# A change to a kernel

A Trainium2 kernel in raw Bass. Each change is traced through the code before it is run; then its result is given, and at the end why.

## The inputs

From the reference program:

~~~python
D_MODEL = 2048
BATCH = 1
SEQ = 256
DEPTH = 1
CHUNK = 64
EPS = 1e-6
M_HEADS = 4
M_DV = 256
M_DQK = 128
M_WIDTH = M_HEADS * M_DV
M_QK_WIDTH = M_HEADS * M_DQK
C_WIDTH = 1024
C_GROUPS = 8
C_KERNEL = 3
D_FF = 5504
F_KERNEL = 3
SPLIT_SIZES = (M_QK_WIDTH, M_QK_WIDTH, M_WIDTH, M_WIDTH, M_HEADS, M_HEADS,
               C_WIDTH, C_WIDTH, C_WIDTH, D_MODEL, D_MODEL)
IN_WIDTH = sum(SPLIT_SIZES)
F_GATE_OFFSET = 2 * M_QK_WIDTH + 2 * M_WIDTH + M_HEADS
N_META = 16
POOL_WIDTH = D_MODEL
POOL_WINDOWS = (2, 4, 8, 16)
POOL_GROUPS = len(POOL_WINDOWS)
POOL_GROUP_DIM = POOL_WIDTH // POOL_GROUPS
LRU_WIDTH = D_MODEL
LRU_HEAD_DIM = 256
LRU_HEADS = LRU_WIDTH // LRU_HEAD_DIM
CONV_WIDTH = 4
LRU_C = 8.0
D_FF_2 = 4 * D_MODEL
NORM_EPS = 1e-6
IN_SPLITS = (POOL_WIDTH,
             POOL_WIDTH + LRU_WIDTH,
             POOL_WIDTH + 2 * LRU_WIDTH,
             POOL_WIDTH + 2 * LRU_WIDTH + D_MODEL)
IN_COLS = POOL_WIDTH + 2 * LRU_WIDTH + 2 * D_MODEL
def setup_inputs(seed=0):
    out = dict(first_inputs(seed))
    for name, value in second_inputs(seed + 1).items():
        if name != "x":
            out[name + "_2"] = value
    return out
def setup_inputs(seed=0):
    import zlib
    import numpy as np
    out = dict(_drawn_inputs(seed))
    spreads = {}
    factors = {'mlstm_head_g': 8.0,
     'norm_ffn_g': 3.693,
     'ffn_conv_b': 3.738,
     'norm1_g_2': 5.058,
     'pool_scale_2': 18.8,
     'conv_b_2': 12.913,
     'gate_a_b_2': 200.0,
     'gate_x_b_2': 200.0,
     'norm2_g_2': 14.487,
     'final_g_2': 22.031}
    for name, (base, spread) in spreads.items():
        noise = np.random.default_rng([zlib.crc32(name.encode()), seed]).standard_normal(out[name].shape)
        drawn = base * np.exp(spread * noise) if base else spread * noise
        out[name] = __import__('jax').numpy.asarray(drawn.astype(out[name].dtype))
    for name, factor in factors.items():
        out[name] = (out[name] * factor).astype(out[name].dtype)
    return out
~~~

## The kernel

This version passes the check below. Parts that the changes do not touch are left out, as marked.

~~~python
import concourse.bass as bass
from concourse import mybir
from contextlib import ExitStack
F32 = mybir.dt.float32
F32R = mybir.dt.float32r
ALU = mybir.AluOpType
ACT = mybir.ActivationFunctionType
AX = mybir.AxisListType
ds = bass.ds
P = 128
D = 2048
T = 256
NT = D // P
META = 16
TM = META + T
GW = 4
CK = 4
NC = GW * P
HALF = CK // 2 * NC
RAW = 4
SLOTS = 4
AHEAD = 3
HEADS, DQK, DV = 4, 128, 256
GATE_COL = 3072
FF_TILES = 43
FF2_TILES = 64
LRU_TILES = NT
EPS = 1e-6
NEG = -1e30
class Phase:
    def __init__(self, name, groups, chunks, unroll=False):
        self.name, self.groups, self.chunks, self.unroll = name, groups, chunks, unroll
        self.bodies = groups // 2
# ... lines 34 to 47 left out
        ph = Phase(name, groups, chunks, name in unrolled)
        ph.g0, ph.c0 = g, c
# ... lines 50 to 54 left out
STAGES = [
# ... lines 56 to 62 left out
COLUMN = {}
# ... lines 64 to 68 left out
def build(nc, a, out):
    PH, GROUPS, CHUNKS = plan()
    ctx = ExitStack()
    with ctx:
        def sb(name, shape, dt=F32, stack=ctx):
            return stack.enter_context(nc.sbuf_tensor(name, shape, dt))
        sems = {}
        def sem(name):
            if name not in sems:
                sems[name] = ctx.enter_context(nc.semaphore(name))
            return sems[name]
# ... lines 80 to 93 left out
        work = sb("work", [P, 8752])
# ... lines 95 to 97 left out
        psum = ctx.enter_context(nc.psum_tensor("psum", [P, 8, 512], F32))
        def view(t, at, *shape):
            n = 1
            for s in shape:
                n *= s
            v = t[:, at:at + n]
            if len(shape) == 2:
                v = v.rearrange("p (a b) -> p a b", b=shape[1])
            return v
        def col(name, i=0):
            return cols[:, COLUMN[name][0] + i:COLUMN[name][0] + i + 1]
        def dcol(name, i):
            return cols[:, ds(COLUMN[name][0] + i, 1)]
        ysum = view(work, 4112, GW, T)
# ... lines 112 to 114 left out
        my = view(misc, 0, GW, T)
        ms = view(misc, 1024, GW, T)
# ... lines 117 to 145 left out
        lam = [sb(f"lam_{j}", [P, NT]) for j in range(4)]
        mask = work[:, 8336:8336 + T]
        onecol = sb("onecol", [P, HEADS, HEADS])
        chunk_loaded = [sem(f"chunk_loaded_{r}") for r in range(RAW)]
        hi_ready, lo_ready, half_used = sem("hi_ready"), sem("lo_ready"), sem("half_used")
        low_copied, psum_freed = sem("low_copied"), sem("psum_freed")
        C_GATES = PH["lru_gates"].c0
        NO_LOW = ("lru_in", "pool_in", "lru_gates")
        n = 0
        for ph in PH.values():
            ph.lc0 = n
            if ph.name not in NO_LOW:
                n += ph.groups
        def loaded_value(c4, gates):
            return 16 * (c4 + 1) + (16 if gates else 0)
        def by_tiles(w):
            return w.rearrange("(k p) n -> p k n", p=P)
# ... lines 163 to 170 left out
        SOURCE = {
# ... lines 172 to 180 left out
        UP_FIRST = {"up_0": 0, "up_1": 16, "up_2": 32, "up_3": 40}
        block = ctx.enter_context(nc.Block())
        def HB(ph):
            return int(4 * ph.chunks)
        def chunk_value(ph, i, loc):
            if isinstance(i, int):
                half = 2 * ph.c0 + HB(ph) * i + loc
                return 16 * (half // 2 // RAW + 1) + (16 if half // 2 >= C_GATES else 0)
            first = ph.c0 // RAW + (HB(ph) // 2 // RAW) * i
            return 16 * (first + loc // 2 // RAW + 1) + (16 if ph.c0 >= C_GATES else 0)
        def last_of_all(ph, i, loc):
            return 2 * ph.c0 + HB(ph) * i + loc >= 2 * CHUNKS
        final_phase = PH["mlp2_3"]
        def half_number(ph, i, loc):
            return 2 * ph.c0 + HB(ph) * i + loc if isinstance(i, int) else loc
        def loop(eng, ph, body):
            if ph.unroll or ph is final_phase:
                for i in range(ph.bodies):
                    body(i)
            else:
                with eng.Fori(0, ph.bodies) as i:
                    body(i)
        STAGE_DMAS = sum(len(r) for r in STAGES)
        @block.sync
        def _(sp):
            sp.dma_start(x_nat, a["x"][0].rearrange("(t p) n -> p t n", p=P)).then_inc(sem("x_loaded"), 16)
            def load(c, c_slot, dst_cols, src):
                if not (isinstance(c, int) and c < RAW):
                    sp.wait_ge(lo_ready, 2 * c - 2 * RAW + 2)
                kt, n = src.shape[1], src.shape[2]
                dst = raw[:, c_slot % RAW, :].rearrange("p (k n) -> p k n", n=dst_cols)[:, 0:kt, 0:n]
                sp.dma_start(dst, src).then_inc(chunk_loaded[c_slot % RAW], 16)
            def load_group(ph, body, i, s):
                nch = ph.chunks
                per_body = 2 * nch
                if ph.name.startswith("up"):
                    tiles = 3 if ph.name == "up_3" else GW
                    first = UP_FIRST[ph.name] * P + s * FF_TILES * P
                    w, k0, c_first = W_up, 0, first
                    column, n = c_first + i * NC, tiles * P
                else:
                    w, k0, c_first = SOURCE[ph.name]
                    column, n = c_first + (2 * i + s) * NC, NC
                for j in range(nch):
                    kt = min(CK, w.shape[1] - k0 - CK * j)
                    cl = s * nch + j
                    load(ph.c0 + per_body * i + cl, cl + (body * per_body if ph.unroll else 0), NC,
                         w[:, k0 + CK * j:k0 + CK * j + kt, ds(column, n)])
            for ph in PH.values():
                if ph.name == "lru_gates":
                    for q in range(4):
                        sp.wait_ge(lo_ready, 2 * (ph.c0 + q) - 2 * RAW + 2)
                        for s, w in enumerate((W_ga, W_gx)):
                            sp.dma_start(raw[:, q, s * HALF:(s + 1) * HALF].rearrange("p (k n) -> p k n", n=256),
                                         w[:, 4 * q:4 * q + 4, :]).then_inc(chunk_loaded[q], 16)
                elif ph.name == "pool_mix":
                    for g in range(4):
                        load(ph.c0 + g, g, NC, W_pool[g])
                elif ph.unroll or ph.name == "qkvo":
                    for i in range(ph.bodies):
                        for s in range(2):
                            load_group(ph, i, i, s)
                else:
                    with sp.Fori(0, ph.bodies) as i:
                        for s in range(2):
                            load_group(ph, 0, i, s)
            for t in range(2):
                sp.wait_ge(sem("out_copied"), 4 * t + 4)
                sp.dma_start(out[0, t * P:(t + 1) * P, :], out_nat[:, t, :]).then_inc(sem("out_stored"), 16)
            sp.wait_ge(sem("out_stored"), 32)
        @block.gpsimd
        def _(pool):
            pool.memset(ident[:, :], 0.0).then_inc(sem("const_cleared"), 1)
            pool.memset(mask, 0.0).then_inc(sem("const_cleared"), 1)
            pool.memset(onecol[:, :, :], 0.0).then_inc(sem("const_cleared"), 1)
            pool.memset(ones[:, :], 1.0).then_inc(sem("ones_ready"), 1)
            pool.memset(eps[:, :], EPS).then_inc(sem("ones_ready"), 1)
            pool.wait_ge(sem("const_cleared"), 3)
            pool.affine_select(out=ident[:, :], in_=ident[:, :], compare_op=ALU.not_equal, fill=1.0,
                               base=0, pattern=[[-1, P]], channel_multiplier=1).then_inc(sem("consts_ready"), 1)
            pool.affine_select(out=mask, in_=mask, compare_op=ALU.is_ge, fill=NEG,
                               base=0, pattern=[[1, T]], channel_multiplier=-1).then_inc(sem("consts_ready"), 1)
            pool.affine_select(out=onecol[:, :, :], in_=onecol[:, :, :], compare_op=ALU.not_equal, fill=1.0,
                               base=0, pattern=[[1, HEADS], [-1, HEADS]], channel_multiplier=0).then_inc(sem("consts_ready"), 1)
        @block.tensor
        def _(pe):
            mm = nc.tensor.matmul
            def spread_row(hd):
                return ident[0:HEADS, hd:hd + 1].to_broadcast([HEADS, P])
            pe.wait_ge(sem("consts_ready"), 3)
            pe.wait_ge(sem("stage_loaded"), STAGE_DMAS * 16)
            for s, rows in enumerate(STAGES):
                nr = sum(n for _, n in rows)
                last = nc.tensor.transpose(psum[:, 4 + s // 4, (s % 4) * P:(s % 4) * P + nr],
# ... lines 275 to 291 left out
            def norm_total(n):
                pe.wait_ge(sem("squares_summed"), 4 * n + 4)
                for q in range(4):
                    last = mm(psum[:, 0, 0:T], ones[:, 0:P], part[:, q, :], start=(q == 0), stop=(q == 3))
                last.then_inc(sem("norm_total"), 1)
            def group(ph, i, s, body, rhs, kts, tiles=GW, waits=()):
                g = ph.g0 + 2 * i + s
                pe.wait_ge(psum_freed, g + 1)
                nh = int(2 * ph.chunks)
                for k in range(nh):
                    if k % 2 == 0 and k // 2 < len(waits):
                        pe.wait_ge(*waits[k // 2])
                    hl = s * nh + k + (body * 2 * nh)
                    pe.wait_ge(lo_ready, 2 * ph.c0 + (2 * nh) * i + s * nh + k + 1)
                    hi = whi[:, hl % SLOTS, :].rearrange("p (k n) -> p k n", n=NC)
                    lo = wlo[:, hl % SLOTS, :].rearrange("p (k n) -> p k n", n=NC)
# ... lines 308 to 343 left out
            def run(name, rhs, kts=NT, tiles=(GW, GW), waits=()):
                ph = PH[name]
                if ph.unroll:
                    for i in range(ph.bodies):
                        for s in range(2):
                            group(ph, i, s, i, rhs, kts, tiles[s], waits)
                else:
                    with pe.Fori(0, ph.bodies) as i:
                        for s in range(2):
                            group(ph, i, s, 0, rhs, kts, tiles[s], waits)
            def from_hn(kt):
                return hn[:, kt, META:META + 2 * T]
            def norm_waits(n):
                return [(sem("norm_split"), 4 * n + q + 1) for q in range(4)]
# ... lines 358 to 384 left out
            def score(hd):
                if hd == 0:
                    pe.wait_ge(sem("z_made"), 1)
                if hd >= 2:
                    pe.wait_ge(sem("st_made"), hd - 1)
                o = psum[:, 6 + hd % 2, :]
                mm(o[:, 0:T], qkvo[:, 4 + hd, 0:P], qkvo[:, hd, :], start=True, stop=True)
                mm(o[:, T:T + P], qkvo[:, 4 + hd, P:T], qkvo[:, hd, P:T], start=True, stop=True)\
                    .then_inc(sem("scores_made"), 1)
            def squares_of(hd):
                pe.wait_ge(sem("num_squared"), hd + 1)
                for v in range(2):
                    last = mm(psum[0:HEADS, 5, 0:T], onecol[:, hd, :], num_sq[hd % 2][:, v, :],
                              start=(hd == 0 and v == 0), stop=(hd == HEADS - 1 and v == 1))
                last.then_inc(sem("squares_used"), 1)
# ... lines 400 to 425 left out
            run("mix_gate", from_hn)
            run("branch_m", lambda kt: act[:, kt, :], kts=8, waits=[(sem("hm_split"), 1), (sem("hm_split"), 2)])
            run("branch_c", lambda kt: act[:, 8 + kt, :], kts=8, waits=[(sem("conv_split"), 1), (sem("conv_split"), 2)])
            run("out1", from_hn, waits=[(sem("merged_split"), q + 1) for q in range(4)])
            norm_total(1)
            from_act = lambda kt: act[:, kt, :]
            run("up_0", from_hn, waits=norm_waits(1))
            run("down_0", from_act, waits=[(sem("ff_split"), q + 1) for q in range(4)])
            run("up_1", from_hn)
            run("down_1", from_act, waits=[(sem("ff_split"), q + 5) for q in range(4)])
            run("up_2", from_hn)
            run("up_3", from_hn, tiles=(3, 3))
            run("down_2", from_act, kts=11, waits=[(sem("ff_split"), q + 9) for q in range(3)])
            norm_total(2)
            norm_total(3)
            for q in range(4):
                pe.wait_ge(sem("norm_split"), 4 * 2 + q + 1)
            pe.wait_ge(sem("lo2_made"), 5)
            for name in ("lru_in", "pool_in"):
# ... lines 445 to 454 left out
            for q in range(4):
                pe.wait_ge(sem("xc_split"), q + 1)
                xq = xc_parts[q % 2]
                for s in range(2):
                    g = ph.g0 + 2 * q + s
                    pe.wait_ge(psum_freed, g + 1)
                    H = 2 * ph.c0 + 2 * q + s
# ... lines 462 to 464 left out
                    for m in range(GW):
                        o = psum[:, 4 * s + m, 0:TM]
                        w = slice(m % 2 * P, (m % 2 + 1) * P)
                        for k in range(2):
# ... lines 469 to 471 left out
                            last = mm(o, lo[:, m // 2, k, w], xq[:, kt, 0:TM], start=False, stop=(k == 1))
                    last.then_inc(half_used, 1)
            run("gelu", from_hn)
            ph = PH["pool_mix"]
            for i in range(2):
                for s in range(2):
                    g4 = 2 * i + s
                    group(ph, i, s, i, lambda kt: act[:, 4 * g4 + kt, :], 4, waits=[(sem("pool_split"), g4 + 1)])
            run("pool_gate", from_hn)
            run("lru_gate", from_hn)
            run("out2", from_act, waits=[(sem("merged2_split"), q + 1) for q in range(4)])
            norm_total(4)
            for q in range(4):
                run(f"mlp1_{q}", from_hn, waits=norm_waits(3) if q == 0 else ())
                run(f"mlp2_{q}", from_act, waits=[(sem("mlp_split"), 4 * q + j + 1) for j in range(4)])
            norm_total(5)
            for t in range(2):
                for q in range(4):
                    pe.wait_ge(sem("final_made"), q + 1)
                    for f in range(4):
                        last = nc.tensor.transpose(psum[:, 4 * t + q, f * P:(f + 1) * P],
# ... lines 493 to 495 left out
        def _(ac):
            A = nc.scalar.activation
            def rows(src, r):
                return src.rearrange("(r p) -> r p", p=P)[0:r, :]
# ... lines 500 to 522 left out
                .then_inc(sem("gate_b_loaded"), 16)
            def split(ph, i, loc):
                hc = 2 * ph.c0 + HB(ph) * i + loc
                n = half_number(ph, i, loc)
                ac.wait_ge(chunk_loaded[n // 2 % RAW], chunk_value(ph, i, loc))
                if not (isinstance(hc, int) and hc < SLOTS):
                    ac.wait_ge(half_used, hc - SLOTS + 1)
                A(whi[:, n % SLOTS, :], raw[:, n // 2 % RAW, n % 2 * HALF:(n % 2 + 1) * HALF], ACT.Copy)\
                    .then_inc(hi_ready, 1)
            def splits(ph, i, s):
                n = HB(ph) // 2
                for k in range(n):
                    loc = AHEAD + s * n + k
                    if not isinstance(i, int) or not last_of_all(ph, i, loc):
                        split(ph, i, loc)
            def low(ph, i, s, bias=None, tiles=GW):
                ac.wait_ge(half_used, HB(ph) * i + 2 * ph.c0 + (s + 1) * (HB(ph) // 2))
                ac.wait_ge(psum_freed, ph.g0 + 2 * i + s + 2)
                if bias is None:
                    A(lowc[:, 0:tiles, :], psum[:, 4 * s:4 * s + tiles, T:2 * T], ACT.Copy).then_inc(low_copied, 1)
                else:
                    for m in range(tiles):
                        last = A(lowc[:, m, :], psum[:, 4 * s + m, T:2 * T], ACT.Identity,
                                 bias=dcol(bias[0], bias[1] + GW * (2 * i + s) + m))
                    last.then_inc(low_copied, 1)
            def run(name, bias=None, tiles=GW, after=None, wide=False):
                ph = PH[name]
                def body(i):
                    for s in range(2):
                        splits(ph, i, s)
                        if not wide:
                            low(ph, i, s, bias, tiles)
                        if after:
                            after(ph, i, s)
                loop(ac, ph, body)
            def square(n, q):
                if n or q:
                    ac.wait_ge(sem("squares_summed"), 4 * n + q)
                A(squares, h[:, 4 * q:4 * q + 4, :], ACT.Square).then_inc(sem("squared"), 1)
            def norm(n, split_at=None):
                ac.wait_ge(sem("norm_total"), n + 1)
                A(rstd[:, :], psum[:, 0, 0:T], ACT.Sqrt, bias=eps[:, 0:1], scale=1.0 / D).then_inc(sem("norm_root"), 1)
                if split_at is not None:
                    for q in range(4):
                        ac.wait_ge(sem("norm_made"), 4 * split_at + q + 1)
                        A(hn[:, 4 * q:4 * q + 4, META:META + T], normed[q % 2], ACT.Copy).then_inc(sem("norm_hi"), 1)
# ... lines 569 to 627 left out
            def mix_sigmoid(ph, i, s):
                ac.wait_ge(psum_freed, ph.g0 + 2 * i + s + 3)
                t = mix_gate[:, ds(GW * (2 * i + s), GW), :]
                A(t, t, ACT.Sigmoid).then_inc(sem("mix_gate_ready"), 1)
            run("mix_gate", bias=("b_in_b", 24), after=mix_sigmoid)
            run("branch_m")
            def merged_high(ph, i, s):
                g = 2 * i + s
                ac.wait_ge(sem("merged"), g + 1)
                A(hn[:, ds(GW * g, GW), META:META + T], mix_gate[:, ds(GW * g, GW), :], ACT.Copy)\
                    .then_inc(sem("merged_hi"), 1)
            run("branch_c", after=merged_high)
            def squares_after(base, n):
                def f(ph, i, s):
                    g = 2 * i + s
                    ac.wait_ge(sem("h_added"), base + g + 1)
                    ac.wait_ge(sem("squares_summed"), 4 * n + g)
                    A(squares, h[:, ds(GW * g, GW), :], ACT.Square).then_inc(sem("squared"), 1)
                return f
            run("out1", after=squares_after(0, 1))
            norm(1, 1)
            def up_after(first, base, tiles=GW):
                def f(ph, i, s):
                    b = base + i
                    ac.wait_ge(psum_freed, ph.g0 + 2 * i + s + 3)
                    for m in range(tiles):
                        t = s * FF_TILES + first + GW * i + m
                        last = A(up_conv[s][:, m, :], up_pad[s][:, m, 2:2 + T], ACT.Identity,
                                 bias=dcol("ffn_conv_b", t), scale=dcol("ffn_w2", t))
                    last.then_inc(sem("ff_tap"), 1)
                    if s == 0:
                        ac.wait_ge(sem("ff_conv"), 2 * b + 1)
                        A(ysum[:, 0:tiles, :], up_conv[0][:, 0:tiles, :], ACT.Sigmoid).then_inc(sem("ff_sigmoid"), 1)
                    else:
                        ac.wait_ge(sem("ff_made"), b + 1)
                        A(act[:, ds(first % 16 + GW * i, tiles), 0:T], normed[0][:, 0:tiles, :], ACT.Copy)\
                            .then_inc(sem("ff_hi"), 1)
# ... lines 665 to 678 left out
            for f in range(NT):
                if f == 0:
                    ac.wait_ge(psum_freed, PH["pool_in"].g0 + 2)
                A(xc[:, f, :], lru_pad[:, f, 3:3 + TM], ACT.Identity,
                  bias=col("conv_b_2", f), scale=col("conv_w_2", 3 * NT + f)).then_inc(sem("lru_tap"), 1)
            def xc_high(q):
                ac.wait_ge(sem("xc_made"), 4 * q + 4)
                if q >= 2:
                    ac.wait_ge(half_used, 2 * PH["lru_gates"].c0 + 2 * (q - 2) + 2)
                A(xc_parts[q % 2][:, :, 0:TM], xc[:, 4 * q:4 * q + 4, :], ACT.Copy).then_inc(sem("xc_hi"), 1)
            xc_high(0)
            xc_high(1)
            run("pool_in", wide=True)
            ph = PH["lru_gates"]
            for q in range(4):
                for s in range(2):
                    splits(ph, q, s)
                for s, (dst, bias) in enumerate(((z_q, "gate_a_b_2"), (i_q, "gate_x_b_2"))):
                    ac.wait_ge(half_used, 2 * ph.c0 + 2 * q + s + 1)
                    if q:
                        ac.wait_ge(sem("lru_scanned"), q)
                    for m in range(GW):
                        last = A(dst[:, m, :], psum[:, 4 * s + m, 0:TM], ACT.Sigmoid, bias=col(bias, 4 * q + m))
                    last.then_inc(sem("gate_sigmoid"), 1)
                ac.wait_ge(sem("log_a_made"), q + 1)
# ... lines 704 to 712 left out
            def gelu(ph, i, s):
                g = 2 * i + s
                ac.wait_ge(psum_freed, ph.g0 + g + 3)
                A(ms, my, ACT.Square).then_inc(sem("gelu_square"), 1)
                ac.wait_ge(sem("gelu_inner"), 2 * g + 2)
                A(ms, ms, ACT.Sigmoid, scale=1.5957691216057308).then_inc(sem("gelu_sigmoid"), 1)
            run("gelu", after=gelu)
            run("pool_mix")
            def gate_sig(name):
                def f(ph, i, s):
                    ac.wait_ge(psum_freed, ph.g0 + 2 * i + s + 3)
                    A(ms, my, ACT.Sigmoid).then_inc(sem(name), 1)
                return f
            def lru_after(ph, i, s):
                g = 2 * i + s
                gate_sig("lru_gate_sigmoid")(ph, i, s)
                ac.wait_ge(sem("merged2"), g + 1)
                A(act[:, ds(GW * g, GW), 0:T], pool_v[:, ds(GW * g, GW), META:TM], ACT.Copy).then_inc(sem("merged2_hi"), 1)
# ... lines 731 to 733 left out
            norm(4, 3)
            def mlp_high(base):
                def f(ph, i, s):
                    g = 2 * i + s
                    ac.wait_ge(sem("mlp_made"), base + g + 1)
                    A(act[:, ds(GW * g, GW), 0:T], normed[0], ACT.Copy).then_inc(sem("mlp_hi"), 1)
                return f
# ... lines 741 to 745 left out
                for q in range(4):
                    ac.wait_ge(sem("out_turned"), 4 * t + q + 1)
                    A(out_nat[:, t, q * 512:(q + 1) * 512], psum[:, 4 * t + q, :], ACT.Copy).then_inc(sem("out_copied"), 1)
        @block.vector
        def _(ve):
            V = nc.vector
            chain = [0]
            def link(ins):
                chain[0] += 1
                ins.then_inc(sem("vector_chain"), 1)
                ve.wait_ge(sem("vector_chain"), chain[0])
            def split(ph, i, loc):
                n = half_number(ph, i, loc)
                ve.wait_ge(hi_ready, 2 * ph.c0 + HB(ph) * i + loc + 1)
                V.tensor_tensor(wlo[:, n % SLOTS, :], raw[:, n // 2 % RAW, n % 2 * HALF:(n % 2 + 1) * HALF],
                                whi[:, n % SLOTS, :].bitcast(F32), ALU.subtract).then_inc(lo_ready, 1)
            def splits(ph, i, s):
                n = HB(ph) // 2
                for k in range(n):
                    loc = AHEAD + s * n + k
                    if not isinstance(i, int) or not last_of_all(ph, i, loc):
                        split(ph, i, loc)
            def total(ph, i, s, dst, tiles=GW, unused=None):
                if unused is not None:
                    ve.wait_ge(*unused)
                ve.wait_ge(low_copied, ph.lc0 + 2 * i + s + 1)
                V.tensor_tensor(dst, psum[:, 4 * s:4 * s + tiles, 0:T], lowc[:, 0:tiles, :], ALU.add)\
                    .then_inc(psum_freed, 1)
            def totalled(ph, i, s):
                ve.wait_ge(psum_freed, ph.g0 + 2 * i + s + 3)
            def run(name, evac):
                ph = PH[name]
                def body(i):
                    for s in range(2):
                        splits(ph, i, s)
                        evac(ph, i, s)
                loop(ve, ph, body)
            def reduce_quarter(n, g):
                ve.wait_ge(sem("squared"), 4 * n + g + 1)
                V.tensor_reduce(part[:, ds(g, 1), :].rearrange("p o t -> p (o t)"), squares.rearrange("p k t -> p t k"),
                                AX.X, ALU.add).then_inc(sem("squares_summed"), 1)
            def low_of(dst, src, high, done):
                V.tensor_tensor(dst, src, high.bitcast(F32), ALU.subtract).then_inc(done, 1)
            H_ADDED = {1: 4, 2: 16, 4: 20, 5: 36}
            def norm(n, g_name, split_at=None, in_place=None, wide=False):
                ve.wait_ge(sem("norm_root"), n + 1)
                if n in H_ADDED:
                    ve.wait_ge(sem("h_added"), H_ADDED[n])
                if n == 0:
                    ve.sem_inc(psum_freed, 1)
                link(V.reciprocal(rstd[:, :], rstd[:, :]))
                if split_at is None:
                    for q in range(4):
                        for m in range(GW):
                            t = h[:, 4 * q + m, :]
                            last = V.scalar_tensor_tensor(t, t, col(g_name, 4 * q + m), rstd[:, :], ALU.mult, ALU.mult)
                        last.then_inc(in_place, 1)
                    return
                def make(q):
                    if q >= 2:
                        ve.wait_ge(sem("norm_split"), 4 * split_at + q - 1)
                        if n == 0:
                            ve.wait_ge(sem("if_used"), q - 1)
                    for m in range(GW):
                        last = V.scalar_tensor_tensor(normed[q % 2][:, m, :], h[:, 4 * q + m, :],
                                                      col(g_name, 4 * q + m), rstd[:, :], ALU.mult, ALU.mult)
                    last.then_inc(sem("norm_made"), 1)
                make(0)
                for q in range(4):
                    if q + 1 < 4:
                        make(q + 1)
                    ve.wait_ge(sem("norm_hi"), 4 * split_at + q + 1)
                    high = hn[:, 4 * q:4 * q + 4, META:META + T]
                    if wide:
                        low_of(lo2[:, 4 * q:4 * q + 4, META:TM], normed[q % 2], high, sem("lo2_made"))
                    low_of(hn[:, 4 * q:4 * q + 4, META + T:META + 2 * T], normed[q % 2], high, sem("norm_split"))
# ... lines 822 to 941 left out
                low_of(act[:, 8 + 4 * q:12 + 4 * q, T:2 * T], conv_in[:, 8 + 4 * q:12 + 4 * q, :],
                       act[:, 8 + 4 * q:12 + 4 * q, 0:T], sem("conv_split"))
            ve.wait_ge(sem("conv_split"), 2)
            run("mix_gate", lambda ph, i, s: total(ph, i, s, mix_gate[:, ds(GW * (2 * i + s), GW), :]))
            def branch_m(ph, i, s):
                g = 2 * i + s
                total(ph, i, s, my, unused=(sem("mixed_m"), g))
                totalled(ph, i, s)
                ve.wait_ge(sem("mix_gate_ready"), 8)
                t = mix_gate[:, ds(GW * g, GW), :]
                V.tensor_tensor(t, t, my, ALU.mult).then_inc(sem("mixed_m"), 1)
            run("branch_m", branch_m)
            def branch_c(ph, i, s):
                g = 2 * i + s
                ve.wait_ge(sem("mixed_m"), 4)
                total(ph, i, s, my, unused=(sem("merged"), g))
                totalled(ph, i, s)
                V.tensor_tensor(ms, mix_gate[:, ds(GW * g + NT, GW), :], my, ALU.mult).then_inc(sem("mixed_c"), 1)
                ve.wait_ge(sem("mixed_c"), g + 1)
                t = mix_gate[:, ds(GW * g, GW), :]
                V.tensor_tensor(t, t, ms, ALU.add).then_inc(sem("merged"), 1)
                ve.wait_ge(sem("merged_hi"), g + 1)
                low_of(hn[:, ds(GW * g, GW), META + T:META + 2 * T], t, hn[:, ds(GW * g, GW), META:META + T],
                       sem("merged_split"))
            run("branch_c", branch_c)
            def residual(base, n=None):
                def f(ph, i, s):
                    g = 2 * i + s
                    total(ph, i, s, ysum, unused=(sem("h_added"), base + g))
                    totalled(ph, i, s)
                    t = h[:, ds(GW * g, GW), :]
                    V.tensor_tensor(t, t, ysum, ALU.add).then_inc(sem("h_added"), 1)
                    if n is not None:
                        reduce_quarter(n, g)
                return f
            run("out1", residual(0, 1))
            norm(1, "norm_ffn_g", split_at=1)
            for s in range(2):
                V.memset(up_pad[s][:, :, 0:2], 0.0).then_inc(sem("up_cleared"), 1)
            ve.wait_ge(sem("up_cleared"), 2)
            def up(first, base, tiles=GW):
                def f(ph, i, s):
                    b = base + i
                    total(ph, i, s, up_pad[s][:, 0:tiles, 2:2 + T], tiles)
                    totalled(ph, i, s)
                    ve.wait_ge(sem("ff_tap"), 2 * b + s + 1)
                    for k in (1, 0):
                        for m in range(tiles):
                            t = s * FF_TILES + first + GW * i + m
                            last = V.scalar_tensor_tensor(up_conv[s][:, m, :], up_pad[s][:, m, k:k + T],
                                                          dcol(f"ffn_w{k}", t), up_conv[s][:, m, :], ALU.mult, ALU.add)
                        if k:
                            last.then_inc(sem("ff_conv_step"), 1)
                            ve.wait_ge(sem("ff_conv_step"), 2 * b + s + 1)
                    last.then_inc(sem("ff_conv"), 1)
                    if s == 0:
                        return
                    ve.wait_ge(sem("ff_conv"), 2 * b + 2)
                    ve.wait_ge(sem("ff_sigmoid"), b + 1)
                    V.tensor_tensor(ysum[:, 0:tiles, :], up_conv[0][:, 0:tiles, :], ysum[:, 0:tiles, :], ALU.mult)\
                        .then_inc(sem("ff_silu"), 1)
                    ve.wait_ge(sem("ff_silu"), b + 1)
                    ve.wait_ge(sem("ff_split"), b)
                    V.tensor_tensor(normed[0][:, 0:tiles, :], ysum[:, 0:tiles, :], up_conv[1][:, 0:tiles, :], ALU.mult)\
                        .then_inc(sem("ff_made"), 1)
                    ve.wait_ge(sem("ff_hi"), b + 1)
                    dst = act[:, ds(first % 16 + GW * i, tiles), :]
                    low_of(dst[:, :, T:2 * T], normed[0][:, 0:tiles, :], dst[:, :, 0:T], sem("ff_split"))
                return f
# ... lines 1011 to 1021 left out
            ve.wait_ge(sem("block_out"), 4)
            norm(3, "norm1_g_2", split_at=2, wide=True)
            V.memset(lru_pad[:, :, 0:3], 0.0).then_inc(sem("lru_cleared"), 1)
            def copy_wide(dst):
                def f(ph, i, s):
                    g = 2 * i + s
                    ve.wait_ge(half_used, 2 * ph.c0 + HB(ph) * i + (s + 1) * (HB(ph) // 2))
                    V.tensor_copy(dst(g), psum[:, 4 * s:4 * s + 4, 0:TM]).then_inc(psum_freed, 1)
                return f
            run("lru_in", copy_wide(lambda g: lru_pad[:, ds(GW * g, GW), 3:3 + TM]))
            totalled(PH["lru_in"], 1, 1)
            ve.wait_ge(sem("lru_cleared"), 1)
            for q in range(4):
# ... lines 1035 to 1044 left out
            def xc_low(q):
                ve.wait_ge(sem("xc_hi"), q + 1)
                x = xc_parts[q % 2]
                low_of(x[:, :, TM:2 * TM], xc[:, 4 * q:4 * q + 4, :], x[:, :, 0:TM], sem("xc_split"))
# ... lines 1049 to 1098 left out
                V.scalar_tensor_tensor(v[:, :, META:TM], src[:, :, META:TM], 1.0 / w, v[:, :, META:TM],
                                       ALU.mult, ALU.subtract).then_inc(sem("pool_diff"), 1)
                ve.wait_ge(sem("pool_hi"), g + 1)
                low_of(act[:, 4 * g:4 * g + 4, T:2 * T], v[:, :, META:TM], act[:, 4 * g:4 * g + 4, 0:T], sem("pool_split"))
            def gelu(ph, i, s):
                g = 2 * i + s
                total(ph, i, s, my, unused=(sem("lru_out"), g))
                totalled(ph, i, s)
                ve.wait_ge(sem("gelu_square"), g + 1)
                V.tensor_scalar(ms, ms, 0.044715, 1.0, ALU.mult, ALU.add).then_inc(sem("gelu_inner"), 1)
                ve.wait_ge(sem("gelu_inner"), 2 * g + 1)
                V.tensor_tensor(ms, ms, my, ALU.mult).then_inc(sem("gelu_inner"), 1)
                ve.wait_ge(sem("gelu_sigmoid"), g + 1)
                V.tensor_tensor(ms, ms, my, ALU.mult).then_inc(sem("gelu_made"), 1)
                ve.wait_ge(sem("gelu_made"), g + 1)
                t = xc[:, ds(GW * g, GW), META:TM]
                V.tensor_tensor(t, t, ms, ALU.mult).then_inc(sem("lru_out"), 1)
            run("gelu", gelu)
            def pool_mix(ph, i, s):
                g = 2 * i + s
                ve.wait_ge(sem("lru_out"), 4)
                total(ph, i, s, my, unused=(sem("pool_out"), g))
                totalled(ph, i, s)
                for m in range(GW):
                    last = V.tensor_scalar(pool_v[:, 4 * g + m, META:TM], my[:, m, :], col("pool_scale_2", 4 * g + m),
                                           None, ALU.mult)
                last.then_inc(sem("pool_out"), 1)
            run("pool_mix", pool_mix)
            def pool_gate(ph, i, s):
                g = 2 * i + s
                total(ph, i, s, my, unused=(sem("pool_out"), 4))
                ve.wait_ge(sem("pool_gate_sigmoid"), g + 1)
                t = pool_v[:, ds(GW * g, GW), META:TM]
                V.tensor_tensor(t, t, ms, ALU.mult).then_inc(sem("pool_gated"), 1)
            run("pool_gate", pool_gate)
            def lru_gate(ph, i, s):
                total(ph, i, s, my)
                g = 2 * i + s
                ve.wait_ge(sem("lru_gate_sigmoid"), g + 1)
                ve.wait_ge(sem("lru_out"), 4)
                V.tensor_tensor(mt, xc[:, ds(GW * g, GW), META:TM], ms, ALU.mult).then_inc(sem("lru_gated"), 1)
                ve.wait_ge(sem("lru_gated"), g + 1)
                ve.wait_ge(sem("pool_gated"), 4)
                t = pool_v[:, ds(GW * g, GW), META:TM]
                V.tensor_tensor(t, t, mt, ALU.add).then_inc(sem("merged2"), 1)
                ve.wait_ge(sem("merged2_hi"), g + 1)
                dst = act[:, ds(GW * g, GW), :]
                low_of(dst[:, :, T:2 * T], t, dst[:, :, 0:T], sem("merged2_split"))
            run("lru_gate", lru_gate)
            run("out2", residual(16, 4))
            norm(4, "norm2_g_2", split_at=3)
            def mlp(base):
                def f(ph, i, s):
                    g = 2 * i + s
                    total(ph, i, s, ysum, unused=(sem("h_added"), 20 + base))
                    totalled(ph, i, s)
                    ve.wait_ge(sem("mlp_split"), base + g)
                    V.scalar_tensor_tensor(normed[0], ysum, 0.0, ysum, ALU.max, ALU.mult).then_inc(sem("mlp_made"), 1)
                    ve.wait_ge(sem("mlp_hi"), base + g + 1)
                    dst = act[:, ds(GW * g, GW), :]
                    low_of(dst[:, :, T:2 * T], normed[0], dst[:, :, 0:T], sem("mlp_split"))
                return f
            for q in range(4):
# ... lines 1162 to 1164 left out
_INS = ["x", "norm_mix_g", "w_in", "b_in", "mlstm_head_g", "w_branch_m", "conv_w", "w_branch_c", "w_out",
# ... lines 1166 to 1169 left out
def kernel(**inputs):
# ... lines 1171 to 1175 left out
    for name in _INS:
        array = np.ascontiguousarray(inputs[name])
        arrays[f"in_{name}"] = array
        args[name] = nc.dram_tensor(f"in_{name}", array.shape, mybir.dt.from_np(array.dtype),
                                    kind="ExternalInput").ap()
    out = nc.dram_tensor("out", (1, T, D), F32, kind="ExternalOutput").ap()
# ... lines 1182 to 1185 left out
~~~

## The check

Each version is built for the chip and then run in the instruction-level simulator with its race detector on. The run must end, and the outputs must be finite and agree with the reference within bounds. A version can fail by a data race, a semaphore race, a deadlock, NaN or inf, wrong values, a read of memory that it has not written, or a refusal by the build. The simulator fills memory that was never written with NaN and refuses most reads of bytes that still belong to an earlier tile. The race detector takes semaphore waits and drains, with what follows from them, as order. Queue order serves between TensorE's matmuls and transposes, except in the row-tile case below; on another engine it does not order a compute instruction's write after an earlier compute instruction's read, whatever the distance. It also counts as data races, when nothing orders them, two engines on one PSUM bank and 32-partition quadrant, reads included; two matmuls from different row tiles of one tiling mode into one bank and quadrant; and two Pool instructions in which different Q7 cores both read or both write the same 16 partitions, the cores being counted from each operand's start partition. A wait on an engine's compute instruction covers its earlier compute instructions. Most reads of SBUF or PSUM bytes last written under another tensor's name are refused, padding included.

## Change 1, to the kernel above

~~~diff
--- before.py
+++ after.py
@@ -149,6 +149,7 @@
         chunk_loaded = [sem(f"chunk_loaded_{r}") for r in range(RAW)]
         hi_ready, lo_ready, half_used = sem("hi_ready"), sem("lo_ready"), sem("half_used")
         low_copied, psum_freed = sem("low_copied"), sem("psum_freed")
+        STARTS_AT_ONE = ("h_added", "mixed_m", "merged", "lru_out", "ff_split", "mlp_split")
         C_GATES = PH["lru_gates"].c0
         NO_LOW = ("lru_in", "pool_in", "lru_gates")
         n = 0
@@ -265,6 +266,7 @@
         @block.tensor
         def _(pe):
             mm = nc.tensor.matmul
+            pe.sem_inc(half_used, 1)
             def spread_row(hd):
                 return ident[0:HEADS, hd:hd + 1].to_broadcast([HEADS, P])
             pe.wait_ge(sem("consts_ready"), 3)
@@ -430,12 +432,12 @@
             norm_total(1)
             from_act = lambda kt: act[:, kt, :]
             run("up_0", from_hn, waits=norm_waits(1))
-            run("down_0", from_act, waits=[(sem("ff_split"), q + 1) for q in range(4)])
+            run("down_0", from_act, waits=[(sem("ff_split"), 1 + q + 1) for q in range(4)])
             run("up_1", from_hn)
-            run("down_1", from_act, waits=[(sem("ff_split"), q + 5) for q in range(4)])
+            run("down_1", from_act, waits=[(sem("ff_split"), 1 + q + 5) for q in range(4)])
             run("up_2", from_hn)
             run("up_3", from_hn, tiles=(3, 3))
-            run("down_2", from_act, kts=11, waits=[(sem("ff_split"), q + 9) for q in range(3)])
+            run("down_2", from_act, kts=11, waits=[(sem("ff_split"), 1 + q + 9) for q in range(3)])
             norm_total(2)
             norm_total(3)
             for q in range(4):
@@ -483,7 +485,7 @@
             norm_total(4)
             for q in range(4):
                 run(f"mlp1_{q}", from_hn, waits=norm_waits(3) if q == 0 else ())
-                run(f"mlp2_{q}", from_act, waits=[(sem("mlp_split"), 4 * q + j + 1) for j in range(4)])
+                run(f"mlp2_{q}", from_act, waits=[(sem("mlp_split"), 1 + 4 * q + j + 1) for j in range(4)])
             norm_total(5)
             for t in range(2):
                 for q in range(4):
@@ -526,7 +528,7 @@
                 n = half_number(ph, i, loc)
                 ac.wait_ge(chunk_loaded[n // 2 % RAW], chunk_value(ph, i, loc))
                 if not (isinstance(hc, int) and hc < SLOTS):
-                    ac.wait_ge(half_used, hc - SLOTS + 1)
+                    ac.wait_ge(half_used, 1 + hc - SLOTS + 1)
                 A(whi[:, n % SLOTS, :], raw[:, n // 2 % RAW, n % 2 * HALF:(n % 2 + 1) * HALF], ACT.Copy)\
                     .then_inc(hi_ready, 1)
             def splits(ph, i, s):
@@ -536,7 +538,7 @@
                     if not isinstance(i, int) or not last_of_all(ph, i, loc):
                         split(ph, i, loc)
             def low(ph, i, s, bias=None, tiles=GW):
-                ac.wait_ge(half_used, HB(ph) * i + 2 * ph.c0 + (s + 1) * (HB(ph) // 2))
+                ac.wait_ge(half_used, 1 + HB(ph) * i + 2 * ph.c0 + (s + 1) * (HB(ph) // 2))
                 ac.wait_ge(psum_freed, ph.g0 + 2 * i + s + 2)
                 if bias is None:
                     A(lowc[:, 0:tiles, :], psum[:, 4 * s:4 * s + tiles, T:2 * T], ACT.Copy).then_inc(low_copied, 1)
@@ -633,14 +635,14 @@
             run("branch_m")
             def merged_high(ph, i, s):
                 g = 2 * i + s
-                ac.wait_ge(sem("merged"), g + 1)
+                ac.wait_ge(sem("merged"), 1 + g + 1)
                 A(hn[:, ds(GW * g, GW), META:META + T], mix_gate[:, ds(GW * g, GW), :], ACT.Copy)\
                     .then_inc(sem("merged_hi"), 1)
             run("branch_c", after=merged_high)
             def squares_after(base, n):
                 def f(ph, i, s):
                     g = 2 * i + s
-                    ac.wait_ge(sem("h_added"), base + g + 1)
+                    ac.wait_ge(sem("h_added"), 1 + base + g + 1)
                     ac.wait_ge(sem("squares_summed"), 4 * n + g)
                     A(squares, h[:, ds(GW * g, GW), :], ACT.Square).then_inc(sem("squared"), 1)
                 return f
@@ -684,7 +686,7 @@
             def xc_high(q):
                 ac.wait_ge(sem("xc_made"), 4 * q + 4)
                 if q >= 2:
-                    ac.wait_ge(half_used, 2 * PH["lru_gates"].c0 + 2 * (q - 2) + 2)
+                    ac.wait_ge(half_used, 1 + 2 * PH["lru_gates"].c0 + 2 * (q - 2) + 2)
                 A(xc_parts[q % 2][:, :, 0:TM], xc[:, 4 * q:4 * q + 4, :], ACT.Copy).then_inc(sem("xc_hi"), 1)
             xc_high(0)
             xc_high(1)
@@ -694,7 +696,7 @@
                 for s in range(2):
                     splits(ph, q, s)
                 for s, (dst, bias) in enumerate(((z_q, "gate_a_b_2"), (i_q, "gate_x_b_2"))):
-                    ac.wait_ge(half_used, 2 * ph.c0 + 2 * q + s + 1)
+                    ac.wait_ge(half_used, 1 + 2 * ph.c0 + 2 * q + s + 1)
                     if q:
                         ac.wait_ge(sem("lru_scanned"), q)
                     for m in range(GW):
@@ -749,6 +751,8 @@
         @block.vector
         def _(ve):
             V = nc.vector
+            for name in STARTS_AT_ONE:
+                ve.sem_inc(sem(name), 1)
             chain = [0]
             def link(ins):
                 chain[0] += 1
@@ -790,7 +794,7 @@
             def norm(n, g_name, split_at=None, in_place=None, wide=False):
                 ve.wait_ge(sem("norm_root"), n + 1)
                 if n in H_ADDED:
-                    ve.wait_ge(sem("h_added"), H_ADDED[n])
+                    ve.wait_ge(sem("h_added"), 1 + H_ADDED[n])
                 if n == 0:
                     ve.sem_inc(psum_freed, 1)
                 link(V.reciprocal(rstd[:, :], rstd[:, :]))
@@ -945,21 +949,21 @@
             run("mix_gate", lambda ph, i, s: total(ph, i, s, mix_gate[:, ds(GW * (2 * i + s), GW), :]))
             def branch_m(ph, i, s):
                 g = 2 * i + s
-                total(ph, i, s, my, unused=(sem("mixed_m"), g))
+                total(ph, i, s, my, unused=(sem("mixed_m"), 1 + g))
                 totalled(ph, i, s)
                 ve.wait_ge(sem("mix_gate_ready"), 8)
                 t = mix_gate[:, ds(GW * g, GW), :]
-                V.tensor_tensor(t, t, my, ALU.mult).then_inc(sem("mixed_m"), 1)
+                V.tensor_tensor(t, t, my, ALU.mult).then_inc(sem("mixed_m"), 1 + 1)
             run("branch_m", branch_m)
             def branch_c(ph, i, s):
                 g = 2 * i + s
-                ve.wait_ge(sem("mixed_m"), 4)
-                total(ph, i, s, my, unused=(sem("merged"), g))
+                ve.wait_ge(sem("mixed_m"), 1 + 4)
+                total(ph, i, s, my, unused=(sem("merged"), 1 + g))
                 totalled(ph, i, s)
                 V.tensor_tensor(ms, mix_gate[:, ds(GW * g + NT, GW), :], my, ALU.mult).then_inc(sem("mixed_c"), 1)
                 ve.wait_ge(sem("mixed_c"), g + 1)
                 t = mix_gate[:, ds(GW * g, GW), :]
-                V.tensor_tensor(t, t, ms, ALU.add).then_inc(sem("merged"), 1)
+                V.tensor_tensor(t, t, ms, ALU.add).then_inc(sem("merged"), 1 + 1)
                 ve.wait_ge(sem("merged_hi"), g + 1)
                 low_of(hn[:, ds(GW * g, GW), META + T:META + 2 * T], t, hn[:, ds(GW * g, GW), META:META + T],
                        sem("merged_split"))
@@ -967,10 +971,10 @@
             def residual(base, n=None):
                 def f(ph, i, s):
                     g = 2 * i + s
-                    total(ph, i, s, ysum, unused=(sem("h_added"), base + g))
+                    total(ph, i, s, ysum, unused=(sem("h_added"), 1 + base + g))
                     totalled(ph, i, s)
                     t = h[:, ds(GW * g, GW), :]
-                    V.tensor_tensor(t, t, ysum, ALU.add).then_inc(sem("h_added"), 1)
+                    V.tensor_tensor(t, t, ysum, ALU.add).then_inc(sem("h_added"), 1 + 1)
                     if n is not None:
                         reduce_quarter(n, g)
                 return f
@@ -1001,7 +1005,7 @@
                     V.tensor_tensor(ysum[:, 0:tiles, :], up_conv[0][:, 0:tiles, :], ysum[:, 0:tiles, :], ALU.mult)\
                         .then_inc(sem("ff_silu"), 1)
                     ve.wait_ge(sem("ff_silu"), b + 1)
-                    ve.wait_ge(sem("ff_split"), b)
+                    ve.wait_ge(sem("ff_split"), 1 + b)
                     V.tensor_tensor(normed[0][:, 0:tiles, :], ysum[:, 0:tiles, :], up_conv[1][:, 0:tiles, :], ALU.mult)\
                         .then_inc(sem("ff_made"), 1)
                     ve.wait_ge(sem("ff_hi"), b + 1)
@@ -1025,7 +1029,7 @@
             def copy_wide(dst):
                 def f(ph, i, s):
                     g = 2 * i + s
-                    ve.wait_ge(half_used, 2 * ph.c0 + HB(ph) * i + (s + 1) * (HB(ph) // 2))
+                    ve.wait_ge(half_used, 1 + 2 * ph.c0 + HB(ph) * i + (s + 1) * (HB(ph) // 2))
                     V.tensor_copy(dst(g), psum[:, 4 * s:4 * s + 4, 0:TM]).then_inc(psum_freed, 1)
                 return f
             run("lru_in", copy_wide(lambda g: lru_pad[:, ds(GW * g, GW), 3:3 + TM]))
@@ -1102,7 +1106,7 @@
                 low_of(act[:, 4 * g:4 * g + 4, T:2 * T], v[:, :, META:TM], act[:, 4 * g:4 * g + 4, 0:T], sem("pool_split"))
             def gelu(ph, i, s):
                 g = 2 * i + s
-                total(ph, i, s, my, unused=(sem("lru_out"), g))
+                total(ph, i, s, my, unused=(sem("lru_out"), 1 + g))
                 totalled(ph, i, s)
                 ve.wait_ge(sem("gelu_square"), g + 1)
                 V.tensor_scalar(ms, ms, 0.044715, 1.0, ALU.mult, ALU.add).then_inc(sem("gelu_inner"), 1)
@@ -1112,11 +1116,11 @@
                 V.tensor_tensor(ms, ms, my, ALU.mult).then_inc(sem("gelu_made"), 1)
                 ve.wait_ge(sem("gelu_made"), g + 1)
                 t = xc[:, ds(GW * g, GW), META:TM]
-                V.tensor_tensor(t, t, ms, ALU.mult).then_inc(sem("lru_out"), 1)
+                V.tensor_tensor(t, t, ms, ALU.mult).then_inc(sem("lru_out"), 1 + 1)
             run("gelu", gelu)
             def pool_mix(ph, i, s):
                 g = 2 * i + s
-                ve.wait_ge(sem("lru_out"), 4)
+                ve.wait_ge(sem("lru_out"), 1 + 4)
                 total(ph, i, s, my, unused=(sem("pool_out"), g))
                 totalled(ph, i, s)
                 for m in range(GW):
@@ -1135,7 +1139,7 @@
                 total(ph, i, s, my)
                 g = 2 * i + s
                 ve.wait_ge(sem("lru_gate_sigmoid"), g + 1)
-                ve.wait_ge(sem("lru_out"), 4)
+                ve.wait_ge(sem("lru_out"), 1 + 4)
                 V.tensor_tensor(mt, xc[:, ds(GW * g, GW), META:TM], ms, ALU.mult).then_inc(sem("lru_gated"), 1)
                 ve.wait_ge(sem("lru_gated"), g + 1)
                 ve.wait_ge(sem("pool_gated"), 4)
@@ -1150,9 +1154,9 @@
             def mlp(base):
                 def f(ph, i, s):
                     g = 2 * i + s
-                    total(ph, i, s, ysum, unused=(sem("h_added"), 20 + base))
+                    total(ph, i, s, ysum, unused=(sem("h_added"), 1 + 20 + base))
                     totalled(ph, i, s)
-                    ve.wait_ge(sem("mlp_split"), base + g)
+                    ve.wait_ge(sem("mlp_split"), 1 + base + g)
                     V.scalar_tensor_tensor(normed[0], ysum, 0.0, ysum, ALU.max, ALU.mult).then_inc(sem("mlp_made"), 1)
                     ve.wait_ge(sem("mlp_hi"), base + g + 1)
                     dst = act[:, ds(GW * g, GW), :]
~~~

### Trace

1. Hunks in order, no judgement.
 - New list `STARTS_AT_ONE`: h_added, mixed_m, merged, lru_out, ff_split, mlp_split.
 - `pe.sem_inc(half_used, 1)` at the head of the tensor stream.
 - TensorE: waits on ff_split and mlp_split rise by 1.
 - ScalarE: waits on half_used (`split`, `low`, `xc_high`, gates), merged and h_added rise by 1.
 - VectorE: `ve.sem_inc(sem(name), 1)` for each listed name at the head of the stream.
 - VectorE: waits on h_added, mixed_m, merged, lru_out, ff_split, mlp_split and half_used rise by 1.
 - VectorE: four increments change from 1 to `1 + 1`: mixed_m, merged, h_added, lru_out. No buffer, bank, shape or index changes.

2. half_used. It starts at 1 and each half still adds 1 (`last.then_inc(half_used, 1)` in the gates; the line inside `group` is left out). After N halves it holds N+1. `low` waits for 1 + HB\*i + 2\*c0 + (s+1)\*HB/2, the same number of halves as before. `split` for half hc=4 waits for 1+4-4+1 = 2, one half used. Is the initial increment able to replace a half's? Every shown wait rises by the same 1, so it does not. Closed for the printed waits.

3. ff_split and mlp_split. Their increments come from `low_of(..., done)`, which still adds `.then_inc(done, 1)`. The value after n quarters is n+1. down_0 waits for 2, 3, 4, 5; down_1 for 6 to 9; mlp2_3 ends at 1+12+3+1 = 17, which is 16 quarters plus 1. `ve.wait_ge(sem("ff_split"), 1 + b)` asks for b quarters. Consistent.

4. The four doubled increments. Start 1, then plus 2 each: after k instructions the value is 1+2k, while the waits ask for 1+k. So from k=2 on a wait can be met early. Hang first: 1+2k is never below 1+k, so no wait is starved. The question for each wait is whether another edge still carries the order.

5. mixed_m in branch_m. `total(..., unused=(sem("mixed_m"), 1 + g))` keeps the write of my behind the previous product's read. For g=2 it asks for 3, which product 0 already gives; product 1 still may be reading my. Is the write then unordered? VectorE's queue does not order a write after an earlier read, so another route is needed. `run` calls `splits(ph, i, s)` before `evac`. For branch_m kts is 8, thus two chunks, HB=8 and four halves per group. With `AHEAD + s * n + k`, the splits before group 2's evacuation are locs 3 to 6 of that body, and loc 3 is the last half of group 2. That split is issued on VectorE after product 1 and increments lo_ready. TensorE waits `pe.wait_ge(lo_ready, ... + k + 1)` for it, half_used reaches `low`, and `low` increments low_copied, for which `total` waits. A wait on an engine's compute instruction covers its earlier compute instructions, so product 1 is complete before my is rewritten. This closes by `ve.wait_ge(low_copied, ph.lc0 + 2 * i + s + 1)`. `group` is partly left out; its lo_ready wait is printed.

6. branch_c's `ve.wait_ge(sem("mixed_m"), 1 + 4)` asks for 5, reached after two products instead of four. The same route holds: low_copied for branch_c's first group covers all of branch_m's evacuations, and the reads of mix_gate come after `total`. The rewrites of my and ms, with merged at 1+g, close likewise.

7. merged as seen from ScalarE. The writer is `V.tensor_tensor(t, t, ms, ALU.add).then_inc(sem("merged"), 1 + 1)` with t = mix_gate tiles 4g to 4g+3. The reader is `ac.wait_ge(sem("merged"), 1 + g + 1)` and then a Copy of the same tiles into hn.
 - g=0: the wait asks for 2. Before the add the value is 1, after it 3. Correct.
 - g=1: the wait asks for 3. Add 0 alone already gives 3. Add 1 is not required.
 - g=2: the wait asks for 4. Add 1 gives 5. Add 2 is not required.
 - g=3: the wait asks for 5. Add 1 suffices, though adds 2 and 3 are needed.

8. Does some other edge order add 1 before ScalarE's Copy for g=1? On ScalarE the sequence is splits(0,1), `low` for group 1, then merged_high. `low` increments low_copied, and only after that does VectorE run `total` for group 1, the ms product, and add 1. So add 1 lies downstream of ScalarE's `low`, and nothing ScalarE waits for between `low` and the Copy comes from after add 1. The lookahead route of step 5 does not help: it covers VectorE work of earlier groups, not the evacuation of the present one. In the other direction, VectorE waits merged_hi only after the add. Hence the read of mix_gate[4:8] on ScalarE and its in-place write on VectorE are unordered, on every schedule. ScalarE would commonly arrive first, since VectorE must still do a total, a product and the add.

9. The same pattern with h_added in `squares_after`: for out1 g=1 ScalarE asks for 1+0+1+1 = 3, which residual add 0 gives, while VectorE's add 1 writes the same h tiles. This comes later than branch_c. `squares_after(16, 4)` has an even larger surplus. `norm(1)` asks for 5 on h_added, but norm_root follows from squares_summed, whose last awaited increment comes from a VectorE reduction issued after all four adds, so that wait is covered.

10. lru_out: `pool_mix` asks for 5, met after two products. VectorE alone waits on it in the printed lines, and low_copied for pool_mix's group covers the earlier gelu evacuations. Closed.

11. Could it be a semaphore race instead? merged is incremented only by VectorE in the printed lines, the initial one at the stream's head and the adds behind it with waits between. For g=1 the value 3 is reached by exactly one sequence, so the meaning of the wait is fixed, merely one add too early. The fault is in the data access.

12. Weighing. The shifts by one in half_used, ff_split and mlp_split are consistent, and most weakened VectorE waits are covered through lo_ready and low_copied. The certain fault met first is branch_c group 1: ScalarE's merged_high reads mix_gate with no order against VectorE's add. The h_added squares follow. Stale values could result as well, but the detector should name the unordered accesses first. The forecast is a data race.

Verdict before the run: it fails with a data race (chance of passing: 3 in 100).

### Result

The version failed with a data race.

~~~text
RaceCondition: Single-core race (core 0)
WRITE(work) without proper synchronization with prior op READ(work) which is Activation instruction #351, but this WRITE is only synchronized with Activation instructions through #350.
Prior Instruction I-13120 : ACT Activation out=[dt.float32r@hn_set:R[Activation_tmp_13118][[8448, 128], [528, 4], [1, 256]]] in=[dt.float32@work_set:R[Activation_tmp_13110][[8752, 128], [1, 1024]], 0, 1, 0] func=ActivationFunctionType.Copy  update:S[merged_hi]++1
Current Instruction I-17202 : DVE TensorTensor out=[dt.float32@work_set:R[DVE_tmp_17207][[8752, 128], [1, 1024]]] in=[dt.float32@work_set:R[DVE_tmp_17207][[8752, 128], [1, 1024]], dt.float32@misc_set+1024:[[4352, 128], [1, 1024]]] op=AluOpType.add  update:S[merged]+=2
~~~

## Trying a fix

Steps 7 and 8 found this. The prior READ(work) is ScalarE's Copy #351, updating merged_hi; the WRITE is VectorE's add with merged+=2, synchronized only through #350. Each add must count one above the initial one; the sibling doubled increments on mixed_m, h_added and lru_out need the same repair.

~~~diff
--- before.py
+++ after.py
@@ -954,5 +954,5 @@
                 ve.wait_ge(sem("mix_gate_ready"), 8)
                 t = mix_gate[:, ds(GW * g, GW), :]
-                V.tensor_tensor(t, t, my, ALU.mult).then_inc(sem("mixed_m"), 1 + 1)
+                V.tensor_tensor(t, t, my, ALU.mult).then_inc(sem("mixed_m"), 1)
             run("branch_m", branch_m)
             def branch_c(ph, i, s):
@@ -964,5 +964,5 @@
                 ve.wait_ge(sem("mixed_c"), g + 1)
                 t = mix_gate[:, ds(GW * g, GW), :]
-                V.tensor_tensor(t, t, ms, ALU.add).then_inc(sem("merged"), 1 + 1)
+                V.tensor_tensor(t, t, ms, ALU.add).then_inc(sem("merged"), 1)
                 ve.wait_ge(sem("merged_hi"), g + 1)
                 low_of(hn[:, ds(GW * g, GW), META + T:META + 2 * T], t, hn[:, ds(GW * g, GW), META:META + T],
@@ -975,5 +975,5 @@
                     totalled(ph, i, s)
                     t = h[:, ds(GW * g, GW), :]
-                    V.tensor_tensor(t, t, ysum, ALU.add).then_inc(sem("h_added"), 1 + 1)
+                    V.tensor_tensor(t, t, ysum, ALU.add).then_inc(sem("h_added"), 1)
                     if n is not None:
                         reduce_quarter(n, g)
@@ -1117,5 +1117,5 @@
                 ve.wait_ge(sem("gelu_made"), g + 1)
                 t = xc[:, ds(GW * g, GW), META:TM]
-                V.tensor_tensor(t, t, ms, ALU.mult).then_inc(sem("lru_out"), 1 + 1)
+                V.tensor_tensor(t, t, ms, ALU.mult).then_inc(sem("lru_out"), 1)
             run("gelu", gelu)
             def pool_mix(ph, i, s):
~~~

After k instructions each of the four semaphores holds 1 + k, exactly what the shifted waits ask for, so merged_high waits for its own add and squares_after for its own residual. No printed wait asks for more: norm(5) needs 37, one plus 36 adds. The initial increments stay. The remaining risk is a left-out wait on a shifted semaphore whose threshold was not raised; a pass is expected. Chance of passing: 93 in 100.

The patched version passed the check.

The pass confirms that raising the start and every shown threshold by one holds with increments of 1. It tests the four restored increments together, so it proves none of them alone; the patched version was not run on a chip. The patch cures the fault and gives up only those four lines of the change, keeping the initial increments. The forecast's 36 adds on `h_added` agree with the printed `H_ADDED[5]`, though some VectorE `run` calls that make them are left out. The try says that the increments on `mixed_m` and `lru_out` need the same repair. That is too strong: by the printed lines other edges cover their weakened waits, and only `merged` and `h_added` have waits on ScalarE that let an unordered access through.

## Why change 1 failed

The rule is that of the check's wording and of the Trainium skill's architecture page: engines synchronise only through semaphores, so the count a wait asks for has to include the instruction whose result it guards, unless another edge already orders the two. Before the change, `merged` started at 0, rose by 1 and was awaited at `g + 1`, which needed the group's own add. After it, `merged` starts at 1 and rises by 2, so for g=1 the wait for 3 is met by add 0 alone. No other edge orders add 1 against ScalarE's Copy of the same tiles.

A chip is exposed too. For `merged`, `low_of` subtracts whatever high was copied, so hi plus lo may largely compensate; early squares of `h` have no such correction and can spoil the norm (not run).

The trace in hindsight. The forecast was right, by the right cause; steps 7 and 8 decided it.

Step 10 is false in "low_copied for pool_mix's group covers the earlier gelu evacuations". With one chunk per group, HB is 4; group 0's splits are locs 3 and 4, while its own halves are locs 0 and 1, so the last `lru_out` product is not covered there. What frees `my` is VectorE's own `ve.wait_ge(sem("gelu_made"), g + 1)`.

Step 9's `squares_after(16, 4)` surplus rested on left-out lines; its out1 fault recounts correctly, though no run showed it alone. The patched version keeps the shifts of steps 2 and 3 and passes, which bears out both steps, left-out lines included.

To carry over. When a semaphore's start value is raised by one and its waits follow, check that each increment stays as it was: with start 1 and step 2, recount the second trip's wait, and look for another edge between the reader on one engine and the in-place write on the other.
